# A change to a kernel

A Trainium2 kernel in raw Bass. Each change is traced through the code before it is run; then its result is given, and at the end why.

## The inputs

From the reference program:

~~~python
D_MODEL = 2048
BATCH = 1
SEQ = 512
DEPTH = 1
CHUNK = 64
Q_BLOCK = 128
N_MIXERS = 3
N_HEADS = 4
HEAD_DIM = 256
ATTN_WIDTH = N_HEADS * HEAD_DIM
DIFF_QK_DIM = HEAD_DIM // 2
D_FF = -(-8 * D_MODEL // (3 * 256)) * 256
RMS_EPS = 1e-6
DIFF_EPS = 1e-5
ALIBI_MAX_EXP = 8.0
HI = lax.Precision.HIGHEST
kernel_name = "chunk_causal_hybrid_fox_stickbreak_diffattn"
_drawn_inputs = setup_inputs
def setup_inputs(seed: int = 0) -> dict:
    key = jax.random.key(seed)
    keys = jax.random.split(key, 20)
    D, H, A = D_MODEL, N_HEADS, ATTN_WIDTH
    n_fox = len(range(0, DEPTH, N_MIXERS))
    n_sb = len(range(1, DEPTH, N_MIXERS))
    n_diff = len(range(2, DEPTH, N_MIXERS))
    def nrm(i, shape, scale):
        return jax.random.normal(keys[i], shape, jnp.float32) * scale
    return {
        "x": nrm(0, (BATCH, SEQ, D), 1.0),
        "norm_mix": 1.0 + nrm(1, (DEPTH, D), 0.02),
        "fox_w_in": nrm(2, (n_fox, D, 3 * A + H), D ** -0.5),
        "fox_b_f": 2.0 + nrm(3, (n_fox, H), 0.5),
        "fox_w_out": nrm(4, (n_fox, A, D), A ** -0.5),
        "sb_w_in": nrm(5, (n_sb, D, 3 * A), D ** -0.5),
        "sb_w_out": nrm(6, (n_sb, A, D), A ** -0.5),
        "diff_w_in": nrm(7, (n_diff, D, 3 * A), D ** -0.5),
        "diff_lambda_q1": nrm(8, (n_diff, DIFF_QK_DIM), 0.1),
        "diff_lambda_k1": nrm(9, (n_diff, DIFF_QK_DIM), 0.1),
        "diff_lambda_q2": nrm(10, (n_diff, DIFF_QK_DIM), 0.1),
        "diff_lambda_k2": nrm(11, (n_diff, DIFF_QK_DIM), 0.1),
        "diff_subln": 1.0 + nrm(12, (n_diff, HEAD_DIM), 0.02),
        "diff_w_out": nrm(13, (n_diff, A, D), A ** -0.5),
        "norm_ffn": 1.0 + nrm(14, (DEPTH, D), 0.02),
        "ffn_w_gate_up": nrm(15, (DEPTH, D, 2 * D_FF), D ** -0.5),
        "ffn_w_down": nrm(16, (DEPTH, D_FF, D), D_FF ** -0.5),
        "final_norm": 1.0 + nrm(17, (D,), 0.02),
    }
def setup_inputs(seed=0):
    import zlib
    import numpy as np
    out = dict(_drawn_inputs(seed))
    spreads = {}
    factors = {'norm_mix': 4.331, 'norm_ffn': 4.0, 'final_norm': 2.822}
    for name, (base, spread) in spreads.items():
        noise = np.random.default_rng([zlib.crc32(name.encode()), seed]).standard_normal(out[name].shape)
        drawn = base * np.exp(spread * noise) if base else spread * noise
        out[name] = __import__('jax').numpy.asarray(drawn.astype(out[name].dtype))
    for name, factor in factors.items():
        out[name] = (out[name] * factor).astype(out[name].dtype)
    return out
~~~

## The kernel

This version passes the check below. Parts that the changes do not touch are left out, as marked.

~~~python
from contextlib import ExitStack
import concourse.bass as bass
from concourse import mybir
F32 = mybir.dt.float32
F32R = mybir.dt.float32r
ALU = mybir.AluOpType
ACT = mybir.ActivationFunctionType
AX = mybir.AxisListType.X
P = 128
SLAB = 2048
RAW = 3
RING = 2
BANK = 512
RMS_EPS = 1e-6
FLT_MAX = 3.4028234e38
QK, VV = 4, 2
PER_HEAD = QK + VV
PASSES = ((0, 0), (0, 1), (1, 0))
class At:
    def __init__(self, off, per=0, i=0):
        assert per % (RAW * RING) == 0
        self.off, self.per, self.i = off, per, i
        self.raw, self.ring = off % RAW, off % RING
    def count(self, more=0):
        return self.per * self.i + (self.off + more)
    def landed(self):
        return (16 * (self.per // RAW)) * self.i + 16 * (self.off // RAW + 1)
    def plus(self, j):
        return At(self.off + j, self.per, self.i)
HALF = 256
QK8 = 8
PART = 1024
G0_PARTS, G_PARTS = 26, 36
G0_PRODUCTS, G_PRODUCTS = 22, 32
G0_HIGHS, G_HIGHS = 18, 28
def counted(first, per, r, more):
    return more if r is None else per * r + (first + more)
class Unit:
    def __init__(self, r, u):
        self.r, self.u = r, u
        self.nth = u - 2 if r is None else u
        self.first = 4 + 7 * self.nth if r is None else 7 * u
    def part(self, e):
        return counted(G0_PARTS, G_PARTS, self.r, self.first + e + 1)
# ... lines 45 to 51 stand in the diff
        return counted(4, 8, self.r, 2 * self.nth + j)
    def silu(self, j):
        return 2 + 2 * self.nth + j if self.r is None else 8 * self.r + (6 + 2 * self.nth + j)
    def act(self):
        return counted(4, 4, self.r, self.u + 1)
LOADS_0 = {("B11", 2): (0, 1), ("B12", 2): (1, 1), ("B22", 2): (4, 2), ("B21", 2): (5, 2),
           ("B11", 3): (2, 2), ("B12", 3): (3, 2), ("B22", 3): (4, 3), ("B21", 3): (5, 3),
           ("gate", 0): (2, 1), ("gate", 1): (3, 1), ("up", 0): (4, 1), ("up", 1): (5, 1),
           ("down", 0): (1, 2), ("down", 1): (0, 2), ("down", 2): (4, 4), ("down", 3): (3, 3),
           ("down", 4): (5, 4), ("down", 5): (2, 3), ("down", 6): (4, 5), ("down", 7): (3, 4)}
LOADS = {("B11", 0): (0, 1), ("B12", 0): (1, 1), ("B22", 0): (4, 1), ("B21", 0): (5, 1),
         ("B11", 1): (2, 1), ("B12", 1): (3, 1), ("B22", 1): (4, 2), ("B21", 1): (5, 2),
         ("B11", 2): (0, 2), ("B12", 2): (1, 2), ("B22", 2): (4, 3), ("B21", 2): (5, 3),
         ("B11", 3): (2, 2), ("B12", 3): (3, 2), ("B22", 3): (4, 4), ("B21", 3): (5, 4),
         ("down", 0): (1, 3), ("down", 1): (0, 3), ("down", 2): (4, 5), ("down", 3): (3, 3),
         ("down", 4): (5, 5), ("down", 5): (2, 3), ("down", 6): (4, 6), ("down", 7): (3, 4)}
SLOT_LOADS_0 = (2, 2, 3, 4, 5, 4)
SLOT_LOADS = (3, 3, 3, 4, 6, 5)
def fox_layer(nc, x, norm_mix, w_in, b_f, w_out, norm_ffn, w_gu, w_down, norm_out, out):
    _, S, D = x.shape
    H = b_f.shape[1]
    A = w_out.shape[1]
    HD = A // H
    F = w_down.shape[1]
    NT, ND = S // P, D // P
    NH = HD // P
    NK = A // P
    NC = D // BANK
    OWN = (3, 2)
    G = 4
    GROUPS = F // P // G
    FFN = 3 * G
    SCALE = HD ** -0.5
    FIRST_WO = PER_HEAD * H
    FIRST_FFN = FIRST_WO + 2 * NC
    SLABS = FIRST_FFN + FFN * GROUPS
    TRI = NT * (NT + 1) // 2 * P
    assert S == BANK and ND * P == SLAB and NC == NT == G == 4 and NH == 2 and GROUPS * G * P == F
# ... lines 90 to 100 left out
    with ExitStack() as ctx:
        def sb(name, shape, dt=F32):
            return ctx.enter_context(nc.sbuf_tensor(name, shape, dt))
        def sem(name):
            return ctx.enter_context(nc.semaphore(name))
# ... lines 106 to 109 left out
        hT = [sb(f"hT_{n}", [P, ND, S], F32R) for n in ("hi", "lo")]
        split = [sb(f"split_{n}", [P, RING, SLAB], F32R) for n in ("hi", "lo")]
        raw = sb("raw", [P, RAW, SLAB])
        oT = [sb(f"oT_{n}", [P, NK, S], F32R) for n in ("hi", "lo")]
        with ExitStack() as later:
            def over(name, cols, dt=F32):
                return later.enter_context(nc.sbuf_tensor(name, [P, cols], dt))
            xres_flat = over("xres", NT * D)
            s3 = [over(f"s3_{n}", 4 * S, F32R) for n in ("hi", "lo")]
            qq = over("qq", 2 * HALF)
            cc = over("cc", S)
            ga = over("ga", S)
        with ExitStack() as later:
            over("under_gain", NT * D)
            gain = over("gain", D)
        with ExitStack() as later:
            over("under_sy", NT * D + 3 * S)
            sy = over("sy", S)
            over("under_sz", 3 * S)
            sz = over("sz", S)
        xres = xres_flat[:].rearrange("p (t d) -> p t d", d=D)
        qk = [[sb(f"{w}T_{n}", [P, NH, S], F32R) for n in ("hi", "lo")] for w in "qk"]
        v = [sb(f"v_{n}", [P, NT, HD], F32R) for n in ("hi", "lo")]
        pT = [sb(f"pT_{n}", [P, TRI], F32R) for n in ("hi", "lo")]
        vT = sb("vT", [P, NH, S])
        decay_h = sb("decay_h", [P, S], F32R)
        tmp = sb("tmp", [P, 4, BANK])
        decay_t = sb("decay_t", [P, S], F32R)
        decay_s = sb("decay_s", [P, S], F32R)
        bound = sb("bound", [P, P])
        wf = sb("wf", [P, ND, H])
        rows = sb("rows", [P, H, 4])
        row_of = sb("row_of", [P, 8])
        head_of = sb("head_of", [P, H])
        bf_all = sb("bf_all", [P, H])
        bf = sb("bf", [P, 1])
        negmax = sb("negmax", [P, NT])
        rowsum = sb("rowsum", [P, NT])
        rinv = sb("rinv", [P, NT])
# ... lines 149 to 154 stand in the diff
        rstd = sb("rstd", [P, NT])
        warm = f32(decay_s[:])
        ps = ctx.enter_context(nc.psum_tensor("ps", [P, 8, BANK], F32))
        PROJ = (0, 1)
        PVB = (2, 3)
        GATE = PVB[0]
        SC = (4, 5, 6, 7)
        YB = ((0, 1, 7, 4), (2, 3, 5, 6))
        GU = ((2, 3), (0, 1))
        def flat(t):
            return t[:, :, :].rearrange("p a b -> p (a b)")
        h_ffn = [flat(t).rearrange("p (h k t) -> p h k t", k=ND, t=HALF) for t in hT]
        def quarter(part, h, second):
            return flat(hT[part])[:, (2 * h + second) * SLAB:(2 * h + second + 1) * SLAB]
        aT = [quarter(part, 1, 0).rearrange("p (f s) -> p f s", s=S) for part in range(2)]
        A11, A12, A22, S1, S2, S3, S4 = (
            [quarter(part, 0, 0) for part in range(2)], [quarter(part, 0, 1) for part in range(2)],
            [quarter(part, 1, 1) for part in range(2)],
            [flat(oT[part])[:, 0:SLAB] for part in range(2)], [flat(oT[part])[:, SLAB:2 * SLAB] for part in range(2)],
            [s3[part][:, :] for part in range(2)], [split[part][:, 1, :] for part in range(2)])
        A21 = [quarter(part, 1, 0) for part in range(2)]
        SEVEN = ((A11, 0), (S1, 1), (S2, 0), (S4, 2), (S3, 0), (A12, 3), (A22, 0))
        def bank_of(u, which):
            return (PROJ + PVB)[(u + which) % 4]
        def slot(n):
            return flat(raw)[:, n * PART:(n + 1) * PART]
        def ring(part, n):
            return split[part][:, 0, (n % 2) * PART:(n % 2 + 1) * PART]
        def parts(r, more):
            return counted(G0_PARTS, G_PARTS, r, more)
        def products_done(r, more):
            return counted(G0_PRODUCTS, G_PRODUCTS, r, more)
        def highs(r, more):
            return counted(G0_HIGHS, G_HIGHS, r, more)
        def y_before(r):
            return NT * NC if r is None else NT * NC * r + 2 * NT * NC
        def n_unit_parts(r):
            return G0_HIGHS if r is None else G_HIGHS
        def place(r, name, i):
            return (LOADS_0 if r is None else LOADS)[name, i]
        def wait_loaded(eng, r, name, i):
            n, nth_load = place(r, name, i)
            eng.wait_ge(part_in[n], 16 * nth_load if r is None else (16 * SLOT_LOADS[n]) * r
                        + 16 * (SLOT_LOADS_0[n] + nth_load))
        def units(r):
            return [Unit(r, u) for u in range(2 if r is None else 0, G)]
# ... lines 201 to 213 left out
        var_step = sem("var_step")
        rstd_ready = sem("rstd_ready")
        h_ready = sem("h_ready")
        scaled = sem("scaled")
        h_pool = sem("h_pool")
        weighted = sem("weighted")
        out_act = sem("out_act")
        out_dve = sem("out_dve")
        h_turned = sem("h_turned")
        hT_hi = sem("hT_hi")
        hT_done = sem("hT_done")
        pad_hi = sem("pad_hi")
        pad_lo = sem("pad_lo")
        warmed = sem("warmed")
        f_done = sem("f_done")
        gate_v = sem("gate_v")
        gate_s = sem("gate_s")
        qk_hi = sem("qk_hi")
        qk_done = sem("qk_done")
        v_taken = sem("v_taken")
        decay_ready = sem("decay_ready")
        s_done = sem("s_done")
        masked = sem("masked")
        max_ready = sem("max_ready")
        exp_done = sem("exp_done")
        inv_ready = sem("inv_ready")
        p_ready = sem("p_ready")
        vt_done = sem("vt_done")
        v_hi = sem("v_hi")
        v_ready = sem("v_ready")
        pt_done = sem("pt_done")
        pt_hi = sem("pt_hi")
        pt_ready = sem("pt_ready")
        pv_done = sem("pv_done")
# ... lines 248 to 253 stand in the diff
        product = sem("product")
        s_sum = sem("s_sum")
        s_hi = sem("s_hi")
        s_lo = sem("s_lo")
        q_copied = sem("q_copied")
        combined = sem("combined")
        y_done = sem("y_done")
        added = sem("added")
        silu_done = sem("silu_done")
        a_done = sem("a_done")
        a_hi = sem("a_hi")
        a_ready = sem("a_ready")
        block = ctx.enter_context(nc.Block())
        def tmp_row(tb):
            return tmp[:, :, :].rearrange("p a b -> p (a b)")[:, p_at[tb]:p_at[tb] + (tb + 1) * P]
        def pad(part):
            return oT[0][:, part * 4:(part + 1) * 4, :].rearrange("p a b -> p (a b)").rearrange(
                "p (k n) -> p k n", n=P)
        def own_chunks(norm, tb, q):
            return NT * sum(OWN[:norm]) + OWN[norm] * tb + q + 1
        def shared_chunks(norm, tb, q):
            return NT * (norm * NC - sum(OWN[:norm])) + (NC - OWN[norm]) * tb + q - OWN[norm] + 1
        def wait_normalised(eng, norm, tb, q):
            if q < OWN[norm]:
                eng.wait_ge(h_ready, own_chunks(norm, tb, q))
            else:
                eng.wait_ge(h_pool, shared_chunks(norm, tb, q))
        DOWN = [(cb, tb) for cb in range(NC) for tb in range(NT)]
        LAST_DOWN = DOWN[:NT * (NC - 2)] + [(2, 0), (2, 1), (3, 0), (3, 1), (2, 2), (3, 2), (2, 3), (3, 3)]
        def nth(cb, tb, last=True):
            return (LAST_DOWN if last else DOWN).index((cb, tb)) + 1
        def down_bank(cb, tb, last):
            return (PROJ + PVB)[tb] if last and cb == NC - 1 else SC[tb]
        def finish_before(cb, tb, finish):
# ... lines 288 to 292 left out
        def squared(cb, tb):
            return NT + NT * NC + nth(cb, tb)
# ... lines 295 to 325 left out
        def _(sp):
            def load(at, view, source, first=False):
                if not first:
                    sp.wait_ge(lo_ready, at.count(1 - RAW))
                sp.dma_start(view, source).then_inc(raw_in[at.raw], 16)
# ... lines 331 to 339 left out
            for tb in range(NT):
                sp.dma_start(xres[:, tb, :], x_v[:, tb, :]).then_inc(x_in[tb], 16)
                if tb == 0:
                    sp.dma_start(gain[:], norm_mix.rearrange("a d -> (a d)").partition_broadcast(P)
                                 ).then_inc(gain_in, 16)
                if tb == 1:
                    with nc.allow_non_contiguous_dma(reason="the gate's four columns"):
                        sp.dma_start(wf[:], w_in_v[:, :, 3 * A:3 * A + H]).then_inc(wf_in, 16)
            sp.dma_start(bf_all[:], b_f.rearrange("a h -> (a h)").partition_broadcast(P)).then_inc(bf_in, 16)
            load_head(0)
            with sp.Fori(1, H) as h:
# ... lines 351 to 357 left out
            def load_part(r, name, i):
                n, _ = place(r, name, i)
                if name == "down":
                    cb, second = divmod(i, 2)
                    k = 2 * second if r is None else G * r + (G + 2 * second)
                    source = w_down_v[:, bass.ds(k, 2), cb * BANK:(cb + 1) * BANK]
                    view = slot(n).rearrange("p (k n) -> p k n", n=BANK)
                else:
                    if r is None and name in ("gate", "up"):
                        up, second, u = name == "up", i, 1
                    else:
                        up, second, u = name in ("B12", "B22"), name in ("B21", "B22"), i
                    col = u * P + up * F if r is None else (G * P) * r + (G * P + u * P + up * F)
                    source = w_gu_v[:, QK8 * second:QK8 * second + QK8, bass.ds(col, P)]
                    view = slot(n).rearrange("p (k n) -> p k n", n=P)
                sp.dma_start(view, source).then_inc(part_in[n], 16)
            def load_units(r):
                every = units(r)
                if r is None:
                    sp.wait_ge(lo_ready, FIRST_FFN)
                    load_part(r, "gate", 0)
                    load_part(r, "gate", 1)
                    sp.wait_ge(lo_ready, FIRST_FFN + 1)
                    load_part(r, "up", 0)
                    load_part(r, "up", 1)
                    sp.wait_ge(lo_ready, FIRST_FFN + 2)
                    load_part(r, "B11", 2)
                    load_part(r, "B12", 2)
                    for n, (name, u) in enumerate((("B11", 3), ("B12", 3), ("B22", 2), ("B21", 2))):
                        sp.wait_ge(t_lo, n + 1)
                        load_part(r, name, u)
                else:
                    for n, name, u in ((1, "B12", 0), (2, "B11", 0), (5, "B21", 0), (6, "B11", 1), (7, "B22", 0),
                                       (8, "B12", 1)):
                        sp.wait_ge(t_lo, parts(r, n - 8))
# ... lines 393 to 404 stand in the diff
                        load_part(r, *(("down", 1) if end else ("B11", u + 2)))
            def is_last(r):
                return isinstance(r, int) and r == GROUPS - 2
# ... lines 408 to 418 stand in the diff
                for i in (6, 7):
                    sp.wait_ge(t_lo, parts(r, n_unit_parts(r) + i - 3))
                    load_part(r, "down", i)
            def load_last(cb):
                n = LAST_RAW[cb]
                sp.dma_start(raw[:, n, :].rearrange("p (k n) -> p k n", n=BANK),
                             w_down_v[:, (GROUPS - 1) * G:GROUPS * G, cb * BANK:(cb + 1) * BANK]
                             ).then_inc(raw_in[n], 16)
            load_group(None)
            with sp.Fori(0, GROUPS - 2) as r:
                load_group(r)
# ... lines 430 to 436 stand in the diff
            sp.wait_ge(lo_ready, LAST + 1)
            load_last(3)
            for tb in range(NT):
                for q, ready, count in ((1, out_act, 1), (3, out_dve, 1), (0, out_dve, 2), (2, out_act, 2)):
                    sp.wait_ge(ready, 2 * tb + count)
                    sp.dma_start(out_v[:, tb, q * BANK:(q + 1) * BANK], y(tb, q)).then_inc(out_done, 16)
            sp.wait_ge(out_done, 16 * NT * NC)
        @block.gpsimd
        def _(pool):
            nc.gpsimd.memset(warm, 0.0).then_inc(const_set, 1)
            nc.gpsimd.memset(half[:], -0.5).then_inc(const_set, 1)
            nc.gpsimd.memset(ident[:], 0.0).then_inc(const_set, 1)
            nc.gpsimd.memset(bound[:], FLT_MAX).then_inc(const_set, 1)
            nc.gpsimd.memset(rows[:], 0.0).then_inc(const_set, 1)
            pool.wait_ge(const_set, 5)
            nc.gpsimd.affine_select(out=ident[:], in_=ident[:], compare_op=ALU.not_equal, fill=1.0, base=0,
                                    pattern=[[-1, P]], channel_multiplier=1).then_inc(const_set, 1)
            for part in range(2):
                nc.gpsimd.memset(oT[0][:, part * 4:(part + 1) * 4, :].bitcast(F32), 0.0).then_inc(const_set, 1)
            nc.gpsimd.affine_select(out=bound[:], in_=bound[:], compare_op=ALU.is_ge, fill=-FLT_MAX, base=0,
                                    pattern=[[-1, P]], channel_multiplier=1).then_inc(const_set, 1)
            nc.gpsimd.affine_select(out=rows[:], in_=rows[:], compare_op=ALU.not_equal, fill=1.0, base=0,
                                    pattern=[[-32, H], [-1, 4]], channel_multiplier=1).then_inc(const_set, 1)
            steps = 0
            def step(ins):
                nonlocal steps
                steps += 1
                ins.then_inc(var_step, 1)
                pool.wait_ge(var_step, steps)
            for norm in range(2):
                for tb in range(NT):
                    v1 = var[:, tb:tb + 1]
                    if norm == 0:
                        pool.wait_ge(sq_done, tb + 1)
                        total = sumsq[:, tb, 0:1]
                    else:
                        pool.wait_ge(sq_done, NT + NT * NC * norm - NT + tb + 1)
                        step(nc.gpsimd.tensor_tensor(out=pairs[:], in0=sumsq[:, tb, 0:2], in1=sumsq[:, tb, 2:4],
                                                     op=ALU.add))
                        step(nc.gpsimd.tensor_tensor(out=v1, in0=pairs[:, 0:1], in1=pairs[:, 1:2], op=ALU.add))
                        total = v1
                    step(nc.gpsimd.tensor_scalar(v1, total, 1.0 / D, RMS_EPS, ALU.mult, ALU.add))
                    nc.gpsimd.tensor_tensor(out=rstd[:, tb:tb + 1], in0=v1, in1=half[:],
                                            op=ALU.pow).then_inc(rstd_ready, 1)
                    if tb == 0:
                        pool.wait_ge(gain_in, 16 * (norm + 1))
                    for q in range(OWN[norm], NC):
                        pool.wait_ge(scaled, shared_chunks(norm, tb, q))
# ... lines 485 to 490 stand in the diff
                pool.wait_ge(sq_done, squared(cb, tb))
                if cb < NC - 1:
                    nc.gpsimd.tensor_tensor(out=y(tb, cb), in0=y(tb, cb), in1=gain_out[:, cb * BANK:(cb + 1) * BANK],
                                            op=ALU.mult).then_inc(weighted, 1)
                if cb == NC - 2:
                    step(nc.gpsimd.tensor_tensor(out=v1, in0=sumsq[:, tb, 0:1], in1=sumsq[:, tb, 1:2], op=ALU.add))
                    step(nc.gpsimd.tensor_tensor(out=v1, in0=v1, in1=sumsq[:, tb, 2:3], op=ALU.add))
                    step(nc.gpsimd.tensor_scalar(v1, v1, 1.0 / D, RMS_EPS, ALU.mult, ALU.add))
                if cb == NC - 1:
                    step(nc.gpsimd.tensor_scalar(v1, sumsq[:, tb, 3:4], 1.0 / D, v1, ALU.mult, ALU.add))
                    nc.gpsimd.tensor_tensor(out=rstd[:, tb:tb + 1], in0=v1, in1=half[:],
                                            op=ALU.pow).then_inc(rstd_ready, 1)
        CONSTS = 10
        @block.scalar
        def _(act):
            def split_hi(at, first=False):
                act.wait_ge(raw_in[at.raw], at.landed())
                if not first:
                    wait_used(act, at.plus(-RING))
                nc.scalar.activation(split[0][:, at.ring, :], raw[:, at.raw, :], ACT.Copy).then_inc(hi_ready, 1)
            def take_hT(norm, tb, chunks=range(NC)):
                for q in chunks:
                    act.wait_ge(h_turned, 4 * NT * norm + 4 * tb + q + 1)
                    nc.scalar.activation(turned_to(0, norm, tb, q),
                                         ps[:, turned(norm, tb, q)[0], :].rearrange("p (c t) -> p c t", t=P),
                                         ACT.Copy).then_inc(hT_hi, 1)
            def scale(norm, tb):
                act.wait_ge(rstd_ready, NT * norm + tb + 1)
                for q in range(OWN[norm], NC):
                    if tb:
                        act.wait_ge(h_turned, 4 * NT * norm + 4 * tb + q - 3)
                    nc.scalar.activation(tmp[:, q, :], y(tb, q), ACT.Copy,
                                         scale=rstd[:, tb:tb + 1]).then_inc(scaled, 1)
            def softmax(h):
# ... lines 525 to 548 left out
            def head(at, h, before=None):
                fresh = before is None
# ... lines 551 to 605 left out
            with act.Fori(1, H) as h:
# ... lines 607 to 614 left out
            act.wait_ge(pt_ready, PT_BANKS * H)
            for cb in range(NC):
                act.dma_start(xres[:, :, cb * BANK:(cb + 1) * BANK],
                              x_v[:, :, cb * BANK:(cb + 1) * BANK]).then_inc(x_in[cb], 16)
            act.dma_start(gain[:], norm_ffn.rearrange("a d -> (a d)").partition_broadcast(P)).then_inc(gain_in, 16)
            def square(count, cb, tb, scratch):
                act.wait_ge(added, count)
                nc.scalar.activation(scratch, y(tb, cb),
                                     ACT.Square, accum_out=sumsq[:, tb, cb:cb + 1]).then_inc(sq_done, 1)
            split_hi(wo.plus(2))
            for cb in range(NC - 1):
                for tb in range(NT):
                    square(NT * cb + tb + 1, cb, tb, ps[:, YB[cb % 2][tb], :])
                split_hi(wo.plus(2 * cb + 3))
                if cb < NC - 2:
                    split_hi(wo.plus(2 * cb + 4))
            last = NC - 1
            for tb in range(NT):
                if tb == NT - 1:
                    split_hi(wo.plus(2 * NC))
                square(NT * last + tb + 1, last, tb, ps[:, YB[last % 2][tb], :])
                if tb == NT - 1:
                    split_hi(wo.plus(2 * NC + 1))
                    scale(1, tb)
                if tb:
                    take_hT(1, tb - 1)
                if tb < NT - 1:
                    scale(1, tb)
            take_hT(1, NT - 1)
            def finish(tb):
                act.wait_ge(rstd_ready, NT * 2 + tb + 1)
                for cb in (1, 2):
                    act.wait_ge(weighted, weighed(cb, tb))
                    nc.scalar.activation(y(tb, cb), y(tb, cb), ACT.Copy,
# ... lines 649 to 654 stand in the diff
                        act.wait_ge(product, products_done(r, n_unit_parts(r) + (n - n_unit_parts(r)) // 2))
                    else:
                        act.wait_ge(y_done, y_before(r) + NT * ((n - n_unit_parts(r)) // 2))
                elif r is None:
                    wait_used(act, At(FIRST_FFN))
                elif n == 0:
                    act.wait_ge(product, products_done(r, 0))
                else:
                    act.wait_ge(y_done, y_before(r))
                nc.scalar.activation(ring(0, n), source, ACT.Copy).then_inc(t_hi, 1)
            def plain_hi(r, n, name, i):
# ... lines 666 to 672 stand in the diff
            def copy_q(at, j):
                act.wait_ge(product, at.product(j))
                act.wait_ge(combined, at.combined(0))
                nc.scalar.activation(qq[:, j * HALF:(j + 1) * HALF], ps[:, bank_of(at.u, j), 0:HALF],
                                     ACT.Copy).then_inc(q_copied, 1)
            def gate_one(at):
                act.wait_ge(combined, at.combined(4))
                nc.scalar.activation(ga[:, 0:HALF], ga[:, 0:HALF], ACT.Silu).then_inc(silu_done, 1)
            def gate_two(at):
                act.wait_ge(product, at.product(6))
                nc.scalar.activation(ga[:, HALF:S], ps[:, bank_of(at.u, 0), 0:HALF], ACT.Silu).then_inc(silu_done, 1)
            def act_hi(r, f, source):
                act.wait_ge(a_done, counted(4, 4, r, f + 1))
                nc.scalar.activation(aT[0][:, f, :], source, ACT.Copy).then_inc(a_hi, 1)
            def unit(at, before, then):
                if before:
                    gate_two(before)
                sum_hi(at, 2)
                copy_q(at, 0)
                if before:
                    act_hi(at.r, before.u, ga[:, :])
                plain_hi(at.r, at.first + 3, "B22", at.u)
                copy_q(at, 1)
                sum_hi(at, 4)
                plain_hi(at.r, at.first + 5, "B21", at.u)
                sum_hi(at, 6)
                if then:
                    plain_hi(at.r, then.first, "B11", then.u)
                elif is_last(at.r):
                    last_hi(0)
                else:
                    down_hi(at.r, 0)
                gate_one(at)
                if then:
# ... lines 707 to 709 left out
            def is_last(r):
                return isinstance(r, int) and r == GROUPS - 2
            def all_units(r):
                every = units(r)
                for at, before, then in zip(every, [None] + every[:-1], every[1:] + [None]):
                    unit(at, before, then)
            def group(r, following):
                all_units(r)
                at = units(r)[-1]
# ... lines 719 to 722 left out
                plain_hi(following, 0, "B11", 0)
                sum_hi(Unit(following, 0), 1)
            def last_hi(cb):
                act.wait_ge(raw_in[LAST_RAW[cb]], LAST_LANDED[cb])
                at = units(GROUPS - 2)[-1]
# ... lines 728 to 760 left out
            plain_hi(None, 4, "B11", 2)
# ... lines 762 to 769 left out
            with act.Fori(0, GROUPS - 2) as r:
                group(r, r + 1)
            all_units(GROUPS - 2)
            at = units(GROUPS - 2)[-1]
# ... lines 774 to 777 left out
            for cb, tb in LAST_DOWN:
# ... lines 779 to 782 left out
                square(NT * NC * GROUPS + nth(cb, tb), cb, tb, tmp[:, tb, :])
                finish_before(cb, tb, finish)
        @block.vector
        def _(dve):
# ... lines 787 to 844 left out
            def head(at, h, head_col, before=None):
                fresh = before is None
# ... lines 847 to 884 left out
            nc.vector.tensor_tensor(row_of[:, 4:5], row_of[:, 0:1], row_of[:, 1:2], ALU.add).then_inc(stat, 1)
            nc.vector.tensor_tensor(row_of[:, 5:6], row_of[:, 2:3], row_of[:, 3:4], ALU.add).then_inc(stat, 1)
# ... lines 887 to 893 left out
            nc.vector.tensor_scalar(z, ps[:, GATE, :], bf[:, 0:1], None, ALU.add).then_inc(gate_v, 1)
# ... lines 895 to 899 left out
            nc.vector.tensor_tensor_scan(cum, z, logs, 0.0, ALU.mult, ALU.add).then_inc(gate_v, 1)
# ... lines 901 to 905 left out
            nc.vector.tensor_scalar(mixed, f32(decay_h[:]), row_of[:, 0:1], row_of[:, 5:6], ALU.mult,
                                    ALU.add).then_inc(gate_v, 1)
            nc.vector.tensor_scalar(z, f32(decay_h[:]), row_of[:, 6:7], row_of[:, 4:5], ALU.mult,
                                    ALU.add).then_inc(gate_v, 1)
            dve.wait_ge(gate_v, 8)
            nc.vector.scalar_tensor_tensor(decay_t[:], logs, row_of[:, 1:2], mixed, ALU.mult,
                                           ALU.add).then_inc(gate_v, 1)
            nc.vector.scalar_tensor_tensor(decay_s[:], logs, row_of[:, 7:8], z, ALU.mult,
                                           ALU.add).then_inc(gate_v, 1)
            dve.wait_ge(gate_v, 10)
            head(At(0, PER_HEAD, 0), 0, head_of[:, 0:1])
            with dve.Fori(1, H) as h:
# ... lines 918 to 924 left out
            def add(count, cb, bank, tb):
                dve.wait_ge(y_done, count)
                part = y(tb, cb)
                nc.vector.tensor_tensor(part, ps[:, bank, :], part, ALU.add).then_inc(added, 1)
            split_lo(wo.plus(2))
            for cb in range(NC - 1):
                dve.wait_ge(x_in[cb], 32)
                for tb in range(NT):
                    add(NT * cb + tb + 1, cb, YB[cb % 2][tb], tb)
# ... lines 934 to 938 left out
            for tb in range(NT):
                if tb == NT - 1:
                    split_lo(wo.plus(2 * NC))
                add(NT * cb + tb + 1, cb, YB[cb % 2][tb], tb)
# ... lines 943 to 959 left out
            def part_lo(r, n, source):
                dve.wait_ge(t_hi, parts(r, n + 1))
# ... lines 962 to 968 left out
                elif r is None:
# ... lines 970 to 974 left out
                nc.vector.tensor_tensor(ring(1, n), source, f32(ring(0, n)), ALU.subtract).then_inc(t_lo, 1)
            def named_lo(r, n, name, i):
                part_lo(r, n, slot(place(r, name, i)[0]))
            def unit_lo(at, e):
                named_lo(at.r, at.first + e, ("B11", "B11", "B11", "B22", "B12", "B21", "B11")[e], at.u)
            def down_lo(r, i):
                named_lo(r, n_unit_parts(r) + i, "down", i)
            def sum_of(at, into, other):
                x1, x2 = (slot(place(at.r, name, at.u)[0]) for name in (into, other))
                nc.vector.tensor_tensor(x1, x1, x2, ALU.add).then_inc(t_sum, 1)
            def first_sum(at):
                dve.wait_ge(t_lo, at.part(0))
                wait_loaded(dve, at.r, "B12", at.u)
                sum_of(at, "B11", "B12")
            def second_sum(at):
                dve.wait_ge(t_lo, at.part(1))
                wait_loaded(dve, at.r, "B22", at.u)
                sum_of(at, "B11", "B22")
            def combine(at, out, j, in0, in1, op):
                nc.vector.tensor_tensor(out, in0, in1, op).then_inc(combined, 1)
            def bank(at, which):
                return ps[:, bank_of(at.u, which), 0:HALF]
            def act_out(r, f, count):
                dve.wait_ge(silu_done, count)
                nc.vector.tensor_tensor(ga[:], ga[:], cc[:], ALU.mult).then_inc(a_done, 1)
            def act_lo(r, f, source):
                dve.wait_ge(a_hi, counted(4, 4, r, f + 1))
                nc.vector.tensor_tensor(aT[1][:, f, :], source, f32(aT[0][:, f, :]),
                                        ALU.subtract).then_inc(a_ready, 1)
            def unit(at, before, then):
                unit_lo(at, 1)
                second_sum(at)
                if before:
                    act_out(at.r, before.u, before.silu(2))
                unit_lo(at, 2)
                if before:
                    act_lo(at.r, before.u, ga[:])
                elif at.r is None:
                    act_lo(None, 0, ga[:])
# ... lines 1014 to 1021 stand in the diff
                nc.vector.tensor_tensor(cc[:, 0:HALF], qq[:, HALF:2 * HALF], bank(at, 0),
                                        ALU.subtract).then_inc(combined, 1)
                unit_lo(at, 4)
                dve.wait_ge(product, at.product(3))
# ... lines 1026 to 1033 stand in the diff
                unit_lo(at, 6)
                dve.wait_ge(product, at.product(5))
                dve.wait_ge(a_ready, counted(4, 4, at.r, at.u))
                nc.vector.tensor_tensor(ga[:, 0:HALF], bank(at, 3), qq[:, 0:HALF], ALU.add).then_inc(combined, 1)
                if then:
                    unit_lo(then, 0)
                    first_sum(then)
                elif is_last(at.r):
                    last_lo(0)
                else:
                    down_lo(at.r, 0)
            def is_last(r):
                return isinstance(r, int) and r == GROUPS - 2
            def all_units(r):
                every = units(r)
                for at, before, then in zip(every, [None] + every[:-1], every[1:] + [None]):
                    unit(at, before, then)
            def group(r, following):
                all_units(r)
                at = units(r)[-1]
                down_lo(r, 1)
                act_out(r, at.u, at.silu(2))
                act_lo(r, at.u, ga[:])
                for cb in range(NC):
                    if cb < NC - 1:
                        down_lo(r, 2 * cb + 2)
                    else:
                        unit_lo(Unit(following, 0), 0)
                        first_sum(Unit(following, 0))
                    for tb in range(NT):
                        add(y_before(r) + nth(cb, tb, last=False), cb, SC[tb], tb)
                    if cb < NC - 1:
                        down_lo(r, 2 * cb + 3)
            def last_lo(cb):
                dve.wait_ge(hi_ready, LAST + cb + 1)
# ... lines 1069 to 1075 left out
            def sum_piece(i):
# ... lines 1077 to 1079 left out
                step(sy[:], f32(A22[0][:, c]), f32(A22[1][:, c]), ALU.add)
# ... lines 1081 to 1083 left out
                step(qq[:], f32(A21[0][:, c]), f32(A21[1][:, c]), ALU.add)
                dve.wait_ge(s_sum, 6 * i + 2)
                step(sy[:], qq[:], sy[:], ALU.subtract)
                step(sz[:], f32(A11[0][:, c]), f32(A11[1][:, c]), ALU.add)
# ... lines 1088 to 1096 left out
            def fourth_piece(i):
                c = slice(i * S, (i + 1) * S)
                dve.wait_ge(s_lo, 12 + i)
                step(qq[:], f32(A12[0][:, c]), f32(A12[1][:, c]), ALU.add)
                dve.wait_ge(s_sum, 24 + 3 * i + 1)
                step(qq[:], qq[:], f32(S2[0][:, c]), ALU.add)
                dve.wait_ge(s_sum, 24 + 3 * i + 2)
                step(qq[:], qq[:], f32(S2[1][:, c]), ALU.add)
# ... lines 1105 to 1127 left out
            with dve.Fori(0, GROUPS - 2) as r:
                group(r, r + 1)
            all_units(GROUPS - 2)
            at = units(GROUPS - 2)[-1]
# ... lines 1132 to 1134 left out
            for cb, tb in LAST_DOWN:
                add(y_before(at.r) + nth(cb, tb), cb, down_bank(cb, tb, True), tb)
# ... lines 1137 to 1140 left out
        def _(pe):
            def products(bank, stationary, moving, tiles, first=True, last=True):
                for t in tiles:
                    for sp, mp in PASSES:
                        ins = nc.tensor.matmul(bank, stationary(sp, t), moving(mp, t),
                                               start=first and t == tiles[0] and (sp, mp) == PASSES[0],
                                               stop=last and t == tiles[-1] and (sp, mp) == PASSES[-1])
# ... lines 1148 to 1204 left out
            def head(at, h, before=None):
                fresh = before is None
# ... lines 1207 to 1250 left out
            with pe.Fori(1, H) as h:
# ... lines 1252 to 1276 left out
            def half(cb, part, tb):
# ... lines 1278 to 1285 left out
            for cb in range(1, NC - 1):
                for part in range(2):
                    for tb in range(NT):
                        half(cb, part, tb)
            for tb, part in ((0, 0), (1, 0), (0, 1), (1, 1), (2, 0), (2, 1), (3, 0), (3, 1)):
                if part == 1 and tb == 2:
                    turn(1, 0)
                half(NC - 1, part, tb)
# ... lines 1294 to 1301 left out
            def plain_part(n, bank, second):
# ... lines 1303 to 1309 left out
                pe.wait_ge(t_lo, n + 1)
# ... lines 1311 to 1314 left out
            def half_product(at, e):
# ... lines 1316 to 1327 left out
                pe.wait_ge(t_lo, at.part(e))
# ... lines 1329 to 1333 left out
            def unit(at):
                first = at.r is None and at.nth == 0
# ... lines 1336 to 1363 left out
            def bank_free(r, cb, tb, last=False):
                before = nth(cb - 1, tb, last) if cb else nth(NC - 1, tb, last=False) - NT * NC
# ... lines 1366 to 1371 left out
            def group(r):
                for at in units(r):
                    unit(at)
                for cb in range(NC):
                    for second in range(2):
                        pe.wait_ge(t_lo, parts(r, n_unit_parts(r) + 2 * cb + second + 1))
                        if cb == 0:
                            pe.wait_ge(a_ready, counted(4, 4, r, 2 * second + 2))
# ... lines 1380 to 1399 left out
            with pe.Fori(0, GROUPS - 2) as r:
                group(r)
            r = GROUPS - 2
            for at in units(r):
# ... lines 1404 to 1409 left out
            pe.wait_ge(a_ready, counted(4, 4, r, G - 1))
# ... lines 1411 to 1414 left out
            pe.wait_ge(a_ready, counted(4, 4, r, G))
# ... lines 1416 to 1439 left out
~~~

## The check

Each version is built for the chip and then run in the instruction-level simulator with its race detector on. The run must end, and the outputs must be finite and agree with the reference within bounds. A version can fail by a data race, a semaphore race, a deadlock, NaN or inf, wrong values, a read of memory that it has not written, or a refusal by the build. The simulator fills memory that was never written with NaN and refuses most reads of bytes that still belong to an earlier tile. The race detector takes semaphore waits and drains, with what follows from them, as order. Queue order serves between TensorE's matmuls and transposes, except in the row-tile case below; on another engine it does not order a compute instruction's write after an earlier compute instruction's read, whatever the distance. It also counts as data races, when nothing orders them, two engines on one PSUM bank and 32-partition quadrant, reads included; two matmuls from different row tiles of one tiling mode into one bank and quadrant; and two Pool instructions in which different Q7 cores both read or both write the same 16 partitions, the cores being counted from each operand's start partition. A wait on an engine's compute instruction covers its earlier compute instructions. Most reads of SBUF or PSUM bytes last written under another tensor's name are refused, padding included.

## Change 1, to the kernel above

~~~diff
--- before.py
+++ after.py
@@ -45,7 +45,9 @@
     def product(self, e):
         return counted(G0_PRODUCTS, G_PRODUCTS, self.r, self.first + e + 1)
     def sums(self, j):
-        return counted(8, 16, self.r, 4 * self.nth + j)
+        return counted(4, 8, self.r, 2 * self.nth + j)
+    def summed(self):
+        return 16 * (self.nth + 1) if self.r is None else 64 * self.r + 16 * (2 + self.nth + 1)
     def combined(self, j):
         return counted(8, 16, self.r, 4 * self.nth + j)
     def copied(self, j):
@@ -149,6 +151,7 @@
         sb("mixer_rest", [P, 248])
         ident = sb("ident", [P, P])
         half = sb("half", [P, 1])
+        turn_of = sb("turn_of", [P, 1])
         sumsq = sb("sumsq", [P, NT, NC])
         pairs = sb("pairs", [P, 2])
         var = sb("var", [P, NT])
@@ -248,6 +251,8 @@
         o_hi = sem("o_hi")
         o_ready = sem("o_ready")
         t_sum = sem("t_sum")
+        sum_in = [sem(f"sum{j}_in") for j in (3, 4)]
+        turns = sem("turns")
         t_hi = sem("t_hi")
         t_lo = sem("t_lo")
         highs_read = sem("highs_read")
@@ -393,12 +398,12 @@
                         load_part(r, name, u)
                 for at in every[:-1]:
                     u, end = at.u, at.u == G - 2
-                    sp.wait_ge(t_sum, at.sums(3))
+                    sp.wait_ge(t_lo, at.part(4))
                     load_part(r, "B22", u + 1)
                     if not (end and is_last(r)):
                         sp.wait_ge(t_lo, at.part(4))
                         load_part(r, *(("down", 0) if end else ("B12", u + 2)))
-                    sp.wait_ge(t_sum, at.sums(4))
+                    sp.wait_ge(t_lo, at.part(6))
                     load_part(r, "B21", u + 1)
                     sp.wait_ge(t_lo, at.part(6))
                     if not (end and is_last(r)):
@@ -408,11 +413,11 @@
             def load_group(r):
                 load_units(r)
                 at = units(r)[-1]
-                sp.wait_ge(t_sum, at.sums(3))
+                sp.wait_ge(t_lo, at.part(4))
                 load_part(r, "down", 2)
                 sp.wait_ge(t_lo, at.part(4))
                 load_part(r, "down", 3)
-                sp.wait_ge(t_sum, at.sums(4))
+                sp.wait_ge(t_lo, at.part(6))
                 load_part(r, "down", 4)
                 sp.wait_ge(t_lo, at.part(6))
                 load_part(r, "down", 5)
@@ -430,7 +435,7 @@
             load_units(GROUPS - 2)
             load_last(0)
             at = units(GROUPS - 2)[-1]
-            sp.wait_ge(t_sum, at.sums(4))
+            sp.wait_ge(t_lo, at.part(6))
             load_last(1)
             sp.wait_ge(t_lo, at.part(6))
             load_last(2)
@@ -485,6 +490,25 @@
                         nc.gpsimd.tensor_tensor(out=tmp[:, q, :], in0=tmp[:, q, :],
                                                 in1=gain[:, q * BANK:(q + 1) * BANK],
                                                 op=ALU.mult).then_inc(h_pool, 1)
+            def add_part(at, j, into, other):
+                x1, x2 = (slot(place(at.r, name, at.u)[0]) for name in (into, other))
+                if at.r is not None or at.nth or j:
+                    pool.wait_ge(turns, counted(4, 8, at.r, 2 * at.nth + j))
+                nc.gpsimd.tensor_tensor(out=turn_of[:], in0=half[:], in1=half[:], op=ALU.add).then_inc(turns, 1)
+                pool.dma_start(x1, x2, accum_op=ALU.add).then_inc(sum_in[j], 16)
+            def unit_sums(at):
+                pool.wait_ge(t_sum, at.sums(2))
+                add_part(at, 0, "B12", "B22")
+                pool.wait_ge(t_lo, at.part(2))
+                wait_loaded(pool, at.r, "B21", at.u)
+                add_part(at, 1, "B11", "B21")
+            for at in units(None):
+                unit_sums(at)
+            with pool.Fori(0, GROUPS - 2) as r:
+                for at in units(r):
+                    unit_sums(at)
+            for at in units(GROUPS - 2):
+                unit_sums(at)
             pool.wait_ge(gain_in, 16 * 3)
             for cb, tb in LAST_DOWN:
                 v1 = var[:, tb:tb + 1]
@@ -649,6 +673,7 @@
                                          scale=rstd[:, tb:tb + 1]).then_inc(out_act, 1)
             def part_hi(r, n, source):
                 if n >= 2:
+                    act.wait_ge(t_lo, parts(r, n - 1))
                     if n - 2 < n_unit_parts(r):
                         act.wait_ge(highs_read, highs(r, n - 1))
                     elif n % 2 == 0:
@@ -666,7 +691,10 @@
                 wait_loaded(act, r, name, i)
                 part_hi(r, n, slot(place(r, name, i)[0]))
             def sum_hi(at, e):
-                act.wait_ge(t_sum, at.sums((0, 1, 2, 0, 3, 0, 4)[e]))
+                if e < 4:
+                    act.wait_ge(t_sum, at.sums(e))
+                else:
+                    act.wait_ge(sum_in[e // 2 - 2], at.summed())
                 part_hi(at.r, at.first + e, slot(place(at.r, "B12" if e == 4 else "B11", at.u)[0]))
             def down_hi(r, i):
                 plain_hi(r, n_unit_parts(r) + i, "down", i)
@@ -1014,8 +1042,6 @@
                     act_lo(None, 1, cc[:])
                     dve.wait_ge(a_ready, 2)
                 unit_lo(at, 3)
-                dve.wait_ge(t_sum, at.sums(2))
-                sum_of(at, "B12", "B22")
                 dve.wait_ge(q_copied, at.copied(2))
                 dve.wait_ge(product, at.product(2))
                 dve.wait_ge(a_done, counted(4, 4, at.r, at.u))
@@ -1026,8 +1052,6 @@
                 dve.wait_ge(combined, at.combined(1))
                 nc.vector.tensor_tensor(cc[:, 0:HALF], bank(at, 2), cc[:, 0:HALF], ALU.add).then_inc(combined, 1)
                 unit_lo(at, 5)
-                dve.wait_ge(t_lo, at.part(2))
-                sum_of(at, "B11", "B21")
                 dve.wait_ge(product, at.product(4))
                 nc.vector.tensor_tensor(cc[:, HALF:S], qq[:, HALF:2 * HALF], bank(at, 0),
                                         ALU.subtract).then_inc(combined, 1)
~~~

### Trace

1. The diff, hunk by hunk.
- `sums(j)` becomes `counted(4, 8, r, 2 * nth + j)`; `summed()` is new.
- `turn_of`, `[P, 1]` fp32, is allocated after `half`.
- New semaphores: `sum_in[0]`, `sum_in[1]`, `turns`.
- `load_units`, `load_group` and `load_last(1)`: SP's `t_sum` waits become `t_lo` waits on `part(4)` and `part(6)`.
- Pool gains two accumulating DMAs per unit, B12 += B22 and B11 += B21, on slots of `raw`, each after an add into `turn_of`.
- `part_hi` gains `wait_ge(t_lo, parts(r, n - 1))` for n >= 2.
- `sum_hi` waits on `t_sum` for e = 1, 2 and on `sum_in` for e = 4, 6.
- VectorE loses two `sum_of` calls and the wait before each.

2. Space, in bytes per partition. `hT` 65536, `split` 32768, `raw` 24576 and `oT` 32768 give 155648. The overlay from `xres` to `ga` is 55296, giving 210944. The mixer tensors through `mixer_rest` reach exactly 55296 when small tensors round to 32 bytes, so `turn_of` lies beyond the overlay. `ident` 512, `sumsq` 64 and five 32-byte tensors bring the total to 211680, against about 212992 usable. Lines 106 to 109 are left out. The printed total leaves about 1300 bytes spare.

3. Counts. D_FF = 5632, so GROUPS = 11: two units for r = None, four each for r = 0..9, 42 in all.
- `t_sum` now gets `first_sum` and `second_sum` only. `sums(1)`, `sums(2)` are 1, 2 and 3, 4 for None; 5, 6 for r = 0, u = 0; and 83, 84 for r = 9, u = 3, which is 42 × 2.
- `summed()` is 16, 32 for None; 48..96 for r = 0; 112 at r = 1, u = 0; and 576 + 96 = 672 = 16 × 42 at the end. `e // 2 - 2` maps 4 to 0 and 6 to 1, the same `j` as in `add_part`.
- `turns` waits are skipped, 1, 2, 3, then 4 at r = 0, and 83 on the last call. Each equals the number of adds already issued, so each write to `turn_of` waits for the one before.

4. Operands. The Trainium skill, "DMA: Bandwidth & Descriptors", ties per-element accumulate to the GpSimd queue, which is where these DMAs are issued. Both sides are `[128, 1024]` fp32 slots of `raw` in SBUF: no cast, no PSUM, contiguous rows, and each destination element named once. The add reads `half`, which Pool set and waited for with `const_set`. All its operands start at partition 0, so every core keeps its own partitions. Nothing reads `turn_of`.

5. B12 += B22 (slots 1 and 4 at r = 0, u = 0). The same page warns that an accumulate beside another access of its destination loses writes. Who touches slot 1?
- `first_sum` reads it. Pool's `wait_ge(t_sum, at.sums(2))` = 6 covers that earlier VectorE instruction, and with it both `wait_loaded` calls, for B12 and B22.
- The next reader is ScalarE's part 4, behind `sum_in[0] >= 48`. `unit_lo(at, 4)` follows through `t_hi`.
- Slot 4 is only read meanwhile, by part 3 on ScalarE and VectorE.
No access to slot 1 overlaps the DMA.

6. B11 += B21 (slots 0 and 5). The last readers of slot 0 are ScalarE's part 2 and `unit_lo(at, 2)`. `pool.wait_ge(t_lo, at.part(2))` = 29 covers the second, and the first through `dve.wait_ge(t_hi, ...)`. `wait_loaded(pool, at.r, "B21", at.u)` asks 16 × (4 + 1) = 80 on `part_in[5]`; for None, u = 2 it asks 32, matching `(5, 2)`. The next reader is part 6, behind `sum_in[1]`. The first DMA may still be in flight, but it touches slots 1 and 4 only.

7. Reloads. Can SP overwrite B22 or B21 while a DMA still reads it?
- B22's slot reloads after `t_lo >= part(4)`. That low waits for high 4, which waits for the full `sum_in[0]` count, so the DMA is complete. It also covers low 3 and high 3.
- B21's slot reloads after `part(6)`, which rests on `sum_in[1]` and covers part 5.
- Down 2 and down 4 use slots 4 and 5 under the same waits.
- `LAST_RAW` is left out. `load_last(1)` now waits for `part(6)` of the last unit, which lies after every access that unit makes to `raw`.

8. Shared DMA semaphores. Can two DMAs fill one count? The next unit's DMA on `sum_in[0]` waits for its `second_sum`, which follows this unit's low 4 on VectorE, and so follows ScalarE's wait. The next on `sum_in[1]` waits for its `part(2)`, later than this unit's low 6. On `part_in[5]`, the next load needs `part(6)`, which follows Pool's own wait. At most one DMA per semaphore is outstanding.

9. Order lost with the removed lines.
- ScalarE's waits on `sums(3)` and `sums(4)` used to place highs 4, 5, 6 and the next unit's high 0 after lows 3 and 5. That order guarded `ring(0, n)` against the read in low n − 2. The new `parts(r, n - 1)` is exactly the count of low n − 2: 29 for n = 4 at r = 0.
- VectorE's removed `t_lo` wait also covered `act_out`'s read of `cc`. The kept `dve.wait_ge(a_done, counted(4, 4, at.r, at.u))` precedes both writes to `cc`.
- `ga[:, 0:HALF]` keeps its `a_ready` wait, and `gate_one` keeps `combined(4)`.

10. Cycles.
- High 4 needs low 2, which needs `gate_two(before)`, earlier on ScalarE. It also needs the first DMA, which needs only `second_sum`.
- High 5 needs low 3, behind `act_hi`, also earlier. High 6 needs low 4, behind both `copy_q` calls and product 2, plus the second DMA, which needs low 2 and B21.
- B21 for u + 1 loads after low 6 of u, and B22 after low 4; both are first needed inside unit u + 1.
- The first down high with n − 2 past the unit parts (n = 30) asks for low 28, which TensorE already waits for before that part's products.
- Pool's h_pool work ends before the sums, and its final norm comes after them.
- The order of parts 0 to 4 for r = None and the body of `last_hi` are left out.
No cycle appears in the printed lines.

11. Values. The operands, destinations and order of the fp32 adds into B11 and B12 equal those of the removed `sum_of` calls, and each high/low split reads the finished sum.

12. Weighing. No fault is certain on any schedule. The riskiest new access is the reload of B22's slot against the DMA reading it, closed by `sp.wait_ge(t_lo, at.part(4))` through `act.wait_ge(sum_in[e // 2 - 2], at.summed())`. Next is the ring overwrite, closed by the added `t_lo` wait. What remains open is the builder's handling of an accumulating DMA inside a Pool loop and the lines left out. The version should pass.

Verdict before the run: it passes the check (chance of passing: 77 in 100).

### Result

The version passed the check. It also gave the right result on a Trainium2 chip.

## Why change 1 passed

A near version failed with a data race:

~~~text
RaceCondition: Single-core race (core 0)
WRITE(split_hi) without proper synchronization with prior op READ(split_hi) which is DVE instruction #298, but this WRITE is only synchronized with DVE instructions through #297.
Prior Instruction I-2361 : DVE TensorTensor wait:S[product]>=5 out=[dt.float32r@split_lo_set:[[4096, 128], [1, 1024]]] in=[dt.float32@raw_set:[[6144, 128], [1, 1024]], dt.float32@split_hi_set:[[4096, 128], [1, 1024]]] op=AluOpType.subtract  update:S[t_lo]++1
[cut]
~~~

From that version to this one:

~~~diff
--- before.py
+++ after.py
@@ -674,4 +674,5 @@
             def part_hi(r, n, source):
                 if n >= 2:
+                    act.wait_ge(t_lo, parts(r, n - 1))
                     if n - 2 < n_unit_parts(r):
                         act.wait_ge(highs_read, highs(r, n - 1))
~~~

The weak place is ScalarE's write to `ring(0, n)`, which reuses the half that VectorE reads in `part_lo` for part n − 2. Before the change, `sum_hi(at, 4)` waited on `t_sum` for `sum_of(at, "B12", "B22")`. VectorE issued that sum after `unit_lo(at, 3)`, so the read was covered.

With the sum moved to a Pool DMA, `sum_in[0]` traces back on VectorE no further than `second_sum`, which precedes `unit_lo(at, 2)`. The added `act.wait_ge(t_lo, parts(r, n - 1))` restores the order, because that count is the increment of low n − 2.

The near version lacks this line. Its message shows a write to `split_hi` ordered only through DVE #297, against the read by #298: I-2361, a subtract that increments `t_lo`, which is `part_lo`. The pair is likely in the first unit, with #297 as `second_sum`, #298 as low n = 6, and the write as high n = 8, where the new wait asks `t_lo` >= 7. The `highs_read` wait stood in that version too and did not cover the read.

The rule fits the message: an overwrite by one compute engine needs a semaphore chain that covers the earlier read by another. The near version on a chip: not run.

The trace in hindsight. Step 9 decided it: it found the order lost with ScalarE's old `t_sum` waits and matched `parts(r, n - 1)` to low n − 2 (29 for n = 4, r = 0). Step 12 ranked this second, behind the B22 reload, yet it is the place where the near version failed.

Step 10 is false in "needs only `second_sum`": that DMA also sits behind `pool.wait_ge(turns, ...)` and Pool's earlier waits, which add no cycle. Step 9 miscounts in "both writes to `cc`": VectorE's `unit` writes `cc` three times, twice to `cc[:, 0:HALF]` and once to `cc[:, HALF:S]`, all after the kept `a_done` wait.

Step 2 rested on a guessed 32-byte rounding and left-out allocations; steps 7 and 10 on the left-out `LAST_RAW`, `last_hi` and r = None order. The run settles the space, those lines and the accumulating DMA inside a Pool loop.

To carry over. When work moves off an engine and its consumer starts waiting on a new semaphore, list the earlier instructions of the old engine that the removed wait also covered. Check that each buffer the consumer overwrites is still ordered after its last reader.
